# A change to a kernel

A Trainium2 kernel in raw Bass. Each change is traced through the code before it is run; then its result is given, and at the end why.

## The inputs

From the reference program:

~~~python
D_MODEL = 1024
BATCH = 1
SEQ = 256
DEPTH = 2
HEAD_DIM = 64
N_MIX_HEADS = D_MODEL // HEAD_DIM
CONV_WIDTH = D_MODEL // 4
CONV_GROUPS = CONV_WIDTH // HEAD_DIM
RET_HEADS = (N_MIX_HEADS - CONV_GROUPS) // 2
MOBA_HEADS = N_MIX_HEADS - CONV_GROUPS - RET_HEADS
RET_WIDTH = RET_HEADS * HEAD_DIM
MOBA_WIDTH = MOBA_HEADS * HEAD_DIM
IN_COLS = 4 * RET_WIDTH + 3 * MOBA_WIDTH + 3 * CONV_WIDTH
CONV_K = 3
RET_CHUNK = 128
MOBA_BLOCK = 256
MOBA_TOPK = 3
MOBA_Q_CHUNK = 16
REL_BUCKETS = 32
REL_MAX_DIST = 128
ROPE_BASE = 10000.0
D_FF = 256 * ((8 * D_MODEL // 3 + 255) // 256)
DN_ALPHA = (2.0 * DEPTH) ** 0.25
DN_BETA = (8.0 * DEPTH) ** -0.25
LN_EPS = 1e-5
F32 = jnp.float32
CTX_LEN = 256
GRID_W = 64
N_Q_HEADS = 8
N_KV_HEADS = 2
GQA_GROUP = N_Q_HEADS // N_KV_HEADS
Q_WIDTH = N_Q_HEADS * HEAD_DIM
KV_WIDTH = N_KV_HEADS * HEAD_DIM
CONV_WIDTH_2 = D_MODEL - Q_WIDTH
CONV_KERNEL = 31
IN_COLS_2 = Q_WIDTH + 2 * KV_WIDTH + 2 * CONV_WIDTH_2
Q_BLOCK = 128
def setup_inputs(seed=0):
    out = dict(first_inputs(seed))
    for name, value in second_inputs(seed + 1).items():
        if name != "x":
            out[name + "_2"] = value
    return out
def setup_inputs(seed=0):
    import zlib
    import numpy as np
    out = dict(_drawn_inputs(seed))
    spreads = {}
    factors = {'rel_bias': 3.522,
     'q_gain_2': 8.0,
     'k_gain_2': 8.0,
     'conv_b_2': 3.861,
     'ln_g_2': 4.602,
     'ln_b_2': 5.14,
     'beta_attn_2': 5.265,
     'beta_conv_2': 5.383,
     'final_g_2': 2.825}
    for name, (base, spread) in spreads.items():
        noise = np.random.default_rng([zlib.crc32(name.encode()), seed]).standard_normal(out[name].shape)
        drawn = base * np.exp(spread * noise) if base else spread * noise
        out[name] = __import__('jax').numpy.asarray(drawn.astype(out[name].dtype))
    for name, factor in factors.items():
        out[name] = (out[name] * factor).astype(out[name].dtype)
    return out
~~~

## The kernel

This version passes the check below. Parts that the changes do not touch are left out, as marked.

~~~python
from collections import namedtuple
from contextlib import ExitStack
import concourse.bass as bass
import numpy as np
from concourse import mybir
F32 = mybir.dt.float32
I32 = mybir.dt.int32
U32 = mybir.dt.uint32
ALU = mybir.AluOpType
ACT = mybir.ActivationFunctionType
AX = mybir.AxisListType.X
P = 128
D = 1024
S = 256
TT = S // P
DK = D // P
L = 2
HD = 64
# ... lines 19 to 29 left out
CW2, TAPS2 = 512, 31
HALO = TAPS2 // 2
QKV2 = QW + 2 * KVW
KV_WORDS = L * (KVH * S + S // P * KVW)
RMS_EPS = 1e-6
EH, EK, TOPK = 8, 128, 16
PICKS = EH * TOPK
N_EXP = EK * EK
LOW = -3.0e38
RING = 8
BESIDE = RING + TT
(SLOT_ROWS, SLOT_G, SLOT_PROJ, SLOT_KV, SLOT_W0B, SLOT_W1B, SLOT_W0A, SLOT_W1A,
 SLOT_W2A, SLOT_W2B, SLOT_W3A, SLOT_W3B) = range(12)
SLOT_FROM_TO = [(0, 72), (0, 76), (0, 76), (0, 76), (0, 256), (0, 256), (24, 256), (24, 256), (76, 256), (76, 256), (76, 256), (76, 256)]
SLOTS_OF_CHUNK = [(SLOT_W0A, SLOT_W0B), (SLOT_W1A,), (SLOT_W2A, SLOT_W2B), (SLOT_W3A, SLOT_W3B)]
PLACES = 8
Fetch = namedtuple("Fetch", ["slot", "place", "turn", "follows", "first"])
def ring_plan(n_rows):
    last, of_row, turns, in_place = [-1] * len(SLOT_FROM_TO), [], [0] * PLACES, [-1] * PLACES
    for n in range(n_rows):
        slot = min((i for i, (a, b) in enumerate(SLOT_FROM_TO) if a <= n < b), key=lambda i: (last[i], i))
        place = slot % PLACES
        of_row.append(Fetch(slot, place, turns[place], in_place[place], last[slot] < 0))
        last[slot] = in_place[place] = n
        turns[place] += 1
    return of_row, turns, last
ROW_AT, TURNS_TAKEN, LAST_USE = ring_plan(256)
NSCALE = 4
LEFT = 26
FOUND = [(0, 0, 1), (0, 1, 2)] + [(t, 2 * q, 2 * q + 2) for t in range(TT) for q in range(4) if t + q]
UPS = 3
# ... lines 61 to 67 stand in the diff
C_COS1, C_SIN1 = C_IOTA + 16, C_IOTA + 16 + TT * 32
C_COS2, C_SIN2 = C_SIN1 + TT * 32, C_SIN1 + 2 * TT * 32
C_END = C_SIN2 + TT * 32
PER_LAYER = ("inputs_loaded rows_loaded late_rows_loaded stored groups_done dve_step silu_ready gates_loaded stat_ready "
             "root_ready norm_ready xT_ready cols_ready proj_ready conv_in_ready rot_ready qkT_ready max_ready probs_ready "
             "probsT_ready ret_ready conv_ready conv_read pad_ready diag_ready act_in_ready act_out_ready merged_ready "
             "catT_ready mix_read y_scale_ready y_read h_ready picksT_ready keysT_ready score_read up_read conv_done "
             "gelu_done hidden_ready picks_ready rows_used gelu_ready coef_ready weights_spread scaled_rows_used scale_ready "
             "h_copied sums_added down_read").split()
Signals = namedtuple("Signals", ["weights_loaded", *PER_LAYER])
class Groups:
    def __init__(self):
        self.n, self.at = 0, {}
    def mark(self, *name):
        self.n += 1
        self.at[name] = self.n
        return 1
    def of(self, *name):
        return self.at[name]
class Banks:
    def __init__(self, pe, banks):
        self.pe, self.banks, self.i, self.read_out = pe, banks, 0, {}
    def take(self, sem, value):
        b = self.banks[self.i % len(self.banks)]
        self.i += 1
        self.hold(b, sem, value)
        return b
    def in_turn(self):
        n = len(self.banks)
        return [self.banks[(self.i + j) % n] for j in range(n)]
    def leave_out(self, b):
        self.banks, self.i = [x for x in self.in_turn() if x != b], 0
    def put_back(self, b):
        self.banks, self.i = [b] + self.in_turn(), 0
# ... lines 102 to 119 left out
def program(nc, A, out):
    with ExitStack() as ctx:
# ... lines 122 to 140 left out
        mod_loaded = [sem(f"mod_loaded{i}") for i in range(2)]
        mod_bias_loaded = sem("mod_bias_loaded")
# ... lines 143 to 155 left out
        layers = [layer_signals(l) for l in range(L)]
# ... lines 157 to 161 left out
        rel_dram = nc.dram_tensor("rel_dram", (MOBA_H, 2 * S - 1), F32, kind="Internal")
# ... lines 163 to 173 left out
        W = sbuf("W", [P, WS, WCOL])
        XT = sbuf("XT", [P, DK, S])
        CT = sbuf("CT", [P, DK, S])
# ... lines 177 to 186 left out
        SC = DOT[:].rearrange("p t n -> p (t n)").rearrange("p (k m) -> p k m", k=DK)
        XF = X[:].rearrange("p t d -> p (t d)")
        MODB = XF[0:1, 0:D]
# ... lines 190 to 193 left out
        KV = sbuf("KV", [P, 2 * D])
# ... lines 195 to 203 left out
        def wview(name, l, o, n):
            return A[name][:, D * o:D * (o + n)].rearrange("l (p k n) -> l p k n", p=P, k=DK)[l]
        def wslot(s, k, n):
            return W[:, s, 0:k * n].rearrange("p (k n) -> p k n", k=k)
# ... lines 208 to 214 left out
        def transposes(pe, s, banks, groups, name, src, n_k, sem_, base, width=P):
            for j in range(0, n_k, 2):
                b = banks.take(sem_, base + j // 2 + 1)
                for k in range(j, min(j + 2, n_k)):
                    for t in range(TT):
                        o = ((k - j) * TT + t) * P
                        ins = nc.tensor.transpose(PS[:, b, o:o + P], src(t, k), ident)
# ... lines 222 to 235 left out
        def first_load(sp, c, layer):
            if layer < L:
                name, n = "w_in", 512
                sp.dma_start(wslot(c, DK, n), wview(name, layer, c * 512, n)).then_inc(first_loaded[c], 16)
            else:
                name, o, n = CHUNKS2[c]
                sp.dma_start(wslot(c, DK, n), wview(name, layer - L, o, n)).then_inc(first_loaded[c], 16)
# ... lines 243 to 256 left out
            sp.dma_start(RAW[0:3 * FT, :], A["ffn_conv_w"].rearrange("l k (f p) -> l (k f) p", p=P)[l]).then_inc(raw_loaded, 16)
            sp.dma_start(RAW[3 * FT:3 * FT + 6, :], A["conv_w"].rearrange("l k (f p) -> l (k f) p", p=P)[l]).then_inc(raw_loaded, 16)
        def pair_slot(n):
            slot = ROW_AT[n].slot
            if slot < SLOT_W0B:
                return B["EARLY"][slot]
            i, half = {SLOT_W0B: (0, 1), SLOT_W1B: (1, 1), SLOT_W0A: (0, 0), SLOT_W1A: (1, 0),
                       SLOT_W2A: (2, 0), SLOT_W2B: (2, 1), SLOT_W3A: (3, 0), SLOT_W3B: (3, 1)}[slot]
            return W[:, i, half * 2 * D:(half + 1) * 2 * D]
        def u_of(n):
            return pair_slot(n)[:, 0:D]
        def v_of(n):
            return pair_slot(n)[:, D:2 * D]
        def pair_in(engine, l, n):
            place = ROW_AT[n].place
            engine.wait_ge(pair_landed[place], 16 * (l * TURNS_TAKEN[place] + ROW_AT[n].turn + 1))
        def beside_slot(l, n):
            i = (l * 2 * PICKS + n) % BESIDE
            return ROWS[:, i, :] if i < RING else ACC[:, i - RING, :]
        def beside_in(engine, l, n):
            n += l * 2 * PICKS
            engine.wait_ge(row_landed[n % BESIDE], 16 * (n // BESIDE + 1))
        def left_slot(i):
            return i if i < RING else 2 + (i - RING) % (RING - 2)
        def left_in(engine, i):
            slot = left_slot(i)
            beside = (L * 2 * PICKS - LEFT - 1 - slot) // BESIDE + 1
            engine.wait_ge(row_landed[slot], 16 * (beside + (1 if i < RING else 2 + (i - RING) // (RING - 2))))
        def left_fetch(i):
            m = PICKS - LEFT + i
            nc.gpsimd.indirect_dma_start(
                ROWS[:, left_slot(i), :], None, one_by_one, bass.IndirectOffsetOnAxis(IDXV[L - 1][:, m:m + 1], 0),
# ... lines 289 to 299 stand in the diff
            src = A["w_mod_2"][l, i * n:(i + 1) * n].rearrange("(p j k n) -> p j k n", p=P, j=MODP, k=DK)
            if g < MOD_FIRST:
# ... lines 302 to 315 stand in the diff
                    rows = slice(32 * j, 32 * j + 32)
                    if k < DK:
                        nc.tensor.matmul(PS[rows, b, 0:MODW], SC[:, k, :], mod_piece(g, j)[:, k, :], start=k == 0, stop=False,
                                         tile_position=(0, 32 * j))
                    else:
                        ins = nc.tensor.matmul(PS[rows, b, 0:MODW], ONE[:], mod_bias_row(g)[:, j * MODW:(j + 1) * MODW], start=False, stop=True,
                                               tile_position=(0, 32 * j))
            ins.then_inc(s.groups_done, groups.mark("mod", g))
            groups.at["mod", g, "bank"] = b
        def mod_act(act, s, groups, g):
            act.wait_ge(s.groups_done, groups.of("mod", g))
            if g >= 2:
                act.wait_ge(mod_stored[g % 2], 32 * (g // 2))
            nc.scalar.copy(MODS[:, g % 2, :], PS[:, groups.at["mod", g, "bank"], 0:MODW]).then_inc(mod_read, 1)
            act.wait_ge(mod_read, g + 1)
            l, i = divmod(g, MODS_N)
            for who in range(2):
                act.dma_start(mod_dram[l, who, i * D:(i + 1) * D].rearrange("(j n) -> j n", j=MODP), MODS[who:P:32, g % 2, :]
                              ).then_inc(mod_stored[g % 2], 16)
        def mod_stored_to(engine, g):
            engine.wait_ge(mod_stored[0], 32 * (g // 2 + 1))
            if g:
                engine.wait_ge(mod_stored[1], 32 * ((g + 1) // 2))
        GAIN = G[:, 0:2 * HD].rearrange("p (i d) -> p i d", i=2)
        MODR = G[0:16, 2 * HD:2 * HD + P]
        COLR = G[0:TAPS2 + 3, 2 * HD + P:2 * HD + P + CW2]
        LNR = G[:, 2 * HD + P + CW2:2 * HD + P + 3 * CW2].rearrange("p (i n) -> p i n", i=2)
        def stream_buffers(ph, latent):
            B = {}
            B["KTC"] = KV[:, 0:L * KVH * S].rearrange("p (l h s) -> p l h s", l=L, h=KVH)
            B["VC"] = KV[:, L * KVH * S:KV_WORDS].rearrange("p (l t n) -> p l t n", l=L, t=TT)
            B["QR"] = sbuf("QR", [P, TT, QW + 2 * KVW], at=ph)
# ... lines 348 to 358 left out
            B["PROJ2"] = sbuf("PROJ2", [P, 2 * D if latent else TT * QKV2], at=ph)
            B["PROJ"] = B["PROJ2"][:, 0:TT * QKV2].rearrange("p (t n) -> p t n", t=TT)
            B["COLC"] = sbuf("COLC", [P, CW2 // P, TAPS2 + 3], at=ph)
            B["MODC"] = sbuf("MODC", [P, 16], at=ph)
            B["ROW"] = [ACC[:, 0, :], ACC[:, 1, :], sbuf("ROW", [P, D], at=ph)[:]]
            AR = ROWS[:].rearrange("p k d -> p (k d)")
            B["U"] = AR[:, 0:2048].rearrange("p (j s) -> p j s", j=8)
            B["PAD"] = AR[:, 2048:2048 + 4 * (S + 2 * HALO)].rearrange("p (j s) -> p j s", j=4)
            B["PR"] = AR[:, 4096:5120].rearrange("p (i n) -> p i n", i=2)
            B["PT"] = AR[:, 5120:6144].rearrange("p (i n) -> p i n", i=2)
            B["T2"] = AR[:, 4096:4736].rearrange("p (t n) -> p t n", t=TT)
            B["Y"] = AR[:, 6144:7168].rearrange("p (t n) -> p t n", t=TT)
            B["O"] = AR[:, 7168:8192].rearrange("p (t n) -> p t n", t=TT)
            B["SC"] = [AR[:, 0:2048], AR[:, 2048:4096]]
            B["QPT"] = AR[:, 6144:8192].rearrange("p (t h s) -> p t h s", t=TT, h=EH)
            B["CAND"] = B["HOT"] = B["QR"][:].rearrange("p t n -> p (t n)")[:, 1024:1280] if latent else AR[:, 4096:6144]
            B["KPT"] = B["QR"][:].rearrange("p t n -> p (t n)")[:, 0:1024].rearrange("p (h k) -> p h k", h=EH)
            B["KEYS"] = B["PROJ2"][:, 0:1024]
            if latent:
                B["EARLY"] = [AR[:, 2 * D:4 * D], G[:, 0:2 * D], B["PROJ2"][:, 0:2 * D], KV[:, 0:2 * D]]
            B["TI"] = sbuf("TI", [P, 2 * EH, TOPK], U32, at=ph)
            B["TF"] = sbuf("TF", [P, 2 * EH, TOPK], at=ph)
            B["BV"] = sbuf("BV", [P, EH, TOPK], at=ph)
            B["BJ"] = sbuf("BJ", [P, EH, TOPK], U32, at=ph)
            B["J"] = sbuf("J", [P, 2, PICKS], U32, at=ph)
            B["JF"] = sbuf("JF", [P, 2, PICKS], at=ph)
            B["EI"] = sbuf("EI", [P, 2 + TT, PICKS], at=ph)
            return B
        HEADS = [[(0, 2), (2, 4), (4, 8)], [(0, 4), (4, 8)]]
        HEADS2 = [[(0, 1), (1, 2), (2, 4), (4, 6), (6, 8)], [(0, 2), (2, 4), (4, 6), (6, 8)]]
        def heads_up_to(heads, t, h):
# ... lines 390 to 396 stand in the diff
            for j in range(CW2 // P):
                nc.tensor.transpose(PS[:, b, j * 34:j * 34 + 34], COLR[:, j * P:(j + 1) * P], ident[0:34, 0:34])
            nc.tensor.transpose(PS[:, b, 136:152], MODR, ident[0:16, 0:16]).then_inc(s.groups_done, groups.mark("cols"))
            groups.at["cols", "bank"] = b
        def stream_pe_turn(pe, s, banks, groups, B, t):
            pe.wait_ge(s.norm_ready, t + 1)
            for j in range(2):
                b = banks.take(s.xT_ready, t * 2 + j + 1)
                for k in range(4):
                    o = (4 * j + k) * P
                    ins = nc.tensor.transpose(PS[:, b, k * P:(k + 1) * P], CT_tok(B)[:, t, o:o + P], ident)
                ins.then_inc(s.groups_done, groups.mark("xT", t, j))
                groups.at["xT", t, j, "bank"] = b
        PROJ2_ORDER = [(c, t) for t in range(TT) for c in range(2)]
        TURNS2 = {0: 0, 1: 1}
        def stream_pe_in(pe, s, banks, groups, B, beside=None, first=0, turned=0):
            for i, (c, t) in enumerate(PROJ2_ORDER):
                o, n = ((0, 512), (512, 256))[c]
                if i in TURNS2 and TURNS2[i] >= turned:
                    stream_pe_turn(pe, s, banks, groups, B, TURNS2[i])
                if c == 0:
                    pe.wait_ge(s.xT_ready, 2 * t + 2)
                if t == 0:
                    weights_in(pe, s, c, first)
                b = banks.take(s.proj_ready, i + 1)
                matmul_rows(pe, b, (0, n), lambda k: XT[:, k, t * P:(t + 1) * P],
                            lambda k: wslot(c, DK, n)[:, k, :], DK).then_inc(s.groups_done, groups.mark("proj", c, t))
                groups.at["proj", c, t, "bank"] = b
            for j in range(8):
                c = 2 + j // 4
                if j % 4 == 0:
                    weights_in(pe, s, c, first)
                b = banks.take(s.conv_in_ready, j + 1)
                matmul_rows(pe, b, (0, S), lambda k: wslot(c, DK, 512)[:, k, (j % 4) * P:(j % 4 + 1) * P],
                            lambda k: XT[:, k, :], DK).then_inc(s.groups_done, groups.mark("u", j))
# ... lines 432 to 437 left out
        def context_mixer_pe(pe, s, banks, groups, B, beside):
# ... lines 439 to 442 left out
            for i in range(n + 3):
# ... lines 444 to 458 left out
                if i in MOD_STEPS:
                    beside(banks, 1 + MOD_STEPS.index(i))
# ... lines 461 to 490 left out
            for t in range(TT):
                for c in range(2):
# ... lines 493 to 495 left out
                    matmul_rows(pe, b, (0, 512), lambda k: CT[:, 4 + k, t * P:(t + 1) * P],
                                lambda k: wslot(c, DK, 512)[:, 4 + k, :], 4).then_inc(s.groups_done, groups.mark("y", c, t))
# ... lines 498 to 509 left out
            for t in range(TT):
                for c in range(2):
                    b = banks.take(s.mix_read, t * 2 + c + 1)
                    matmul_rows(pe, b, (0, 512), lambda k: CT[:, k, t * P:(t + 1) * P],
                                lambda k: wslot(c, DK, 512)[:, k, :], 4).then_inc(s.groups_done, groups.mark("mix", c, t))
# ... lines 515 to 521 left out
        def peer_pe(pe, s, banks, groups, B, heads, first=0):
# ... lines 523 to 531 left out
            def queries(t, u, within=None):
# ... lines 533 to 536 left out
                groups.at["pq", t, u, "bank"] = b
                for h in range(h0, h1):
# ... lines 539 to 541 left out
                    ins = matmul_rows(pe, b, ((h - h0) * P, (h - h0 + 1) * P), lambda k: wslot(2 + j, DK, 512)[:, k, i * P:(i + 1) * P],
                                      lambda k: XT[:, k, t * P:(t + 1) * P], DK)
                    if within and h == h0:
                        within(t, u - 1)
                ins.then_inc(s.groups_done, groups.mark("pq", t, u))
# ... lines 547 to 562 left out
        def latent_mixer_pe(pe, s, banks, groups, B, first):
# ... lines 564 to 612 left out
            def product(name, t, c, sem, value):
# ... lines 614 to 618 left out
                matmul_rows(pe, b, (0, 512), lambda k: CT[:, k0 + k, t * P:(t + 1) * P],
                            lambda k: wslot(c, DK, 512)[:, k0 + k, :], 4).then_inc(s.groups_done, groups.mark("product", name, t, c))
# ... lines 621 to 697 left out
        def stream_sp(sp, s, groups, B, l, who, beside=None, first=0, left=False, before=None):
# ... lines 699 to 701 left out
            for c in range(0 if first else WS):
                name, o, n = CHUNKS2[c]
                sp.dma_start(wslot(c, DK, n), wview(name, l, o, n)).then_inc(s.weights_loaded[c], 16)
            def gates():
                for i in range(3):
                    sp.dma_start(B["ROW"][i], m[:, (2 + i) * D:(3 + i) * D].to_broadcast([P, D])).then_inc(s.gates_loaded, 16)
            def late_chunk(c):
                name, o, n = CHUNKS2[c]
                sp.dma_start(wslot(c % WS, DK, n), wview(name, l, o, n)).then_inc(s.weights_loaded[c % WS], 16)
            if beside:
                beside(late_chunk, gates)
            else:
# ... lines 714 to 718 left out
                for c in range(4, 8):
                    last = {4: ("proj", 0, 1), 5: ("proj", 1, 1), 6: ("u", 3), 7: ("u", 7)}[c]
                    sp.wait_ge(s.groups_done, groups.of(*last))
                    late_chunk(c)
# ... lines 723 to 746 left out
        def stream_act_in(act, s, groups, B, nk, beside=None, left=False, turned=0, rooted=0):
            bank = bank_for(act, s, groups)
            for i, (c, t) in enumerate(PROJ2_ORDER):
# ... lines 750 to 752 left out
                b = bank("proj", c, t)
# ... lines 754 to 772 left out
        def context_mixer_act(act, s, groups, B, beside):
# ... lines 774 to 782 left out
            for i in range(n + 2):
                if i - 1 in MOD_STEPS:
                    beside(1 + MOD_STEPS.index(i - 1))
# ... lines 786 to 828 left out
        def peer_act(act, s, groups, B, heads):
# ... lines 830 to 835 left out
            def queries_in(t, u):
                h0, h1 = heads[t][u]
                b = bank("pq", t, u)
# ... lines 839 to 953 left out
        def stream_pool(pool, s, groups, B, left=False):
# ... lines 955 to 967 left out
        def norm_steps(dve, s, link):
# ... lines 969 to 979 left out
            def sum_squares(src, width, n=TT):
                i = cur["stat"] % 2
                for t in range(n):
                    ins = nc.vector.tensor_tensor_reduce(PROD[:, 0:width], src(t), src(t), 1.0, 0.0, ALU.mult,
# ... lines 984 to 1005 left out
        def stream_dve_in(dve, s, link, norms, groups, B, SRC, l, latent, stage, left=False, turned=0):
# ... lines 1007 to 1035 left out
            if latent:
                cos, sin = angles(C_COS2), angles(C_SIN2)
                for a, b in ((0, 8), (8, 10)):
                    src = B["PROJ"][:, :, a * HD:b * HD].rearrange("p t (h d) -> p t h d", h=b - a)
                    q1, q2 = src[:, :, :, 0:32], src[:, :, :, 32:64]
# ... lines 1041 to 1044 left out
                    for half, (f1, f2, op) in enumerate(((cb, sb_, ALU.subtract), (sb_, cb, ALU.add))):
                        nc.vector.tensor_tensor(t1, q1, f1, ALU.mult)
                        link(nc.vector.tensor_tensor(t2, q2, f2, ALU.mult))
                        if a == 0:
                            dst = [B["QR"][:, :, 0:QW].rearrange("p t (h d) -> p t h d", h=n)[:, :, :, half * 32:half * 32 + 32]]
                        else:
                            dst = [kdst[:, :, :, c, half * 32:half * 32 + 32] for c in range(2)]
# ... lines 1052 to 1083 left out
        def context_mixer_dve(dve, s, link, norms, groups, B, SRC):
# ... lines 1085 to 1128 left out
            link(nc.vector.tensor_scalar(B["ROW"][2], B["ROW"][2], 1.0, None, ALU.add))
            for t in range(TT):
# ... lines 1131 to 1137 left out
                link(nc.vector.tensor_tensor(H[:, t, :], H[:, t, :], B["ROW"][0], ALU.mult))
# ... lines 1139 to 1141 left out
                link(nc.vector.scalar_tensor_tensor(H[:, t, :], SRC[:, t, :], r[:, 0:1], B["ROW"][2], ALU.mult, ALU.mult))
                nc.vector.tensor_tensor(H[:, t, :], H[:, t, :], B["ROW"][1], ALU.add).then_inc(s.h_ready, 1)
        def latent_mixer_dve(dve, s, link, norms, groups, B, SRC):
# ... lines 1145 to 1160 left out
            def squares(src, i, at):
                width = src.shape[-1]
                return nc.vector.tensor_tensor_reduce(PROD[:, 0:width], src, src, 1.0, 0.0, ALU.mult, ALU.add, st[:, i % 2, at:at + 1])
# ... lines 1164 to 1180 left out
            def scaled_h(t, i):
                r = inverse(i, 1)
                link(nc.vector.scalar_tensor_tensor(H[:, t, :], SRC[:, t, :], r[:, 0:1], B["ROW"][2], ALU.mult, ALU.mult))
            def shifted_h(t):
                nc.vector.tensor_tensor(H[:, t, :], H[:, t, :], B["ROW"][1], ALU.add).then_inc(s.h_ready, 1)
# ... lines 1186 to 1204 left out
            link(nc.vector.tensor_scalar(B["ROW"][2], B["ROW"][2], 1.0, None, ALU.add))
# ... lines 1206 to 1211 left out
            link(nc.vector.tensor_tensor(H[:, 0, :], H[:, 0, :], B["ROW"][0], ALU.mult))
# ... lines 1213 to 1227 left out
            def second_gate():
                dve.wait_ge(s.mix_read, 4)
                link(nc.vector.scalar_tensor_tensor(H[:, 1, :], H[:, 1, :], ri[:, 0, 1:2], B["ROW"][0], ALU.mult, ALU.mult))
# ... lines 1231 to 1237 left out
        def search_for(dve, s, link, B, heads, latent, silus):
            def best(vals, idx, src, these):
                for rnd in range(2):
                    o = slice(8 * rnd, 8 * rnd + 8)
                    for g in these:
                        ins = nc.vector.max(vals[:, g, o], src[:, g, :])
                    link(ins)
                    for g in these:
                        ins = nc.vector.max_index(idx[:, g, o], vals[:, g, o], src[:, g, :])
                    link(ins)
                    if rnd == 0:
                        for g in these:
                            ins = nc.vector.match_replace(src[:, g, :], vals[:, g, o], src[:, g, :], LOW)
# ... lines 1251 to 1319 left out
        with ExitStack() as ph:
            BC = stream_buffers(ph, False)
            CX = sbuf("CX", [P, TT, D], at=ph)
            of_context = Groups()
            AR = ROWS[:].rearrange("p k d -> p (k d)")
            ACCF, HF = (x[:].rearrange("p t d -> p (t d)") for x in (ACC, H))
            PIECES = [[AR[:, 0:2 * D], AR[:, 2 * D:4 * D], AR[:, 4 * D:6 * D], BC["QKT"][:]], [AR[:, 6 * D:8 * D], HF, KV[:], ACCF]]
            QRF, VF, EIF = (BC[name][:].rearrange("p t n -> p (t n)") for name in ("QR", "V", "EI"))
            SCR = BC["BV"][:].rearrange("p h k -> p (h k)")[0:16, :]
            SCS = BC["TF"][:].rearrange("p g k -> p (g k)")[0:16, 0:P]
            REL = BC["TV"][:].rearrange("p g k -> p (g k)")[0:REL_BUCKETS + 1, 0:MOBA_H]
            BUCK = EIF[0:REL_BUCKETS + 1, 0:2 * S - 1]
            RELT = VF[0:MOBA_H, 0:2 * S - 1]
            NB = 3 * P
            HANK = [BC["PROJ2"][:, h * NB:(h + 1) * NB] for h in range(4)] + [QRF[:, h * NB:(h + 1) * NB] for h in range(2)]
            BIASES = [BC["QKT"][:, h * NB:(h + 1) * NB] for h in range(5)] + [QRF[:, 2 * NB:3 * NB]]
            of_setup = Groups()
            def setup_pe(pe, banks):
                s, groups = layers[0], of_setup
                pe.wait_ge(consts_loaded, 16)
                pe.wait_ge(s.silu_ready, 1)
                b = banks.take(s.cols_ready, 1)
                nc.tensor.transpose(PS[:, b, 0:16], SCS, ident[0:16, 0:16]).then_inc(s.groups_done, groups.mark("sc"))
                groups.at["sc", "bank"] = b
                pe.wait_ge(s.rows_loaded, 2 * 16)
                pe.wait_ge(s.dve_step, 4)
                b = banks.take(act_step, 1)
                nc.tensor.matmul(PS[0:MOBA_H, b, 0:2 * S - 1], REL, BUCK, start=True, stop=True).then_inc(s.groups_done, groups.mark("rel"))
                groups.at["rel", "bank"] = b
                pe.wait_ge(s.cols_ready, 1)
                mod_pe(pe, s, banks, groups, 0)
                pe.wait_ge(s.late_rows_loaded, 12 * 16)
                for h in range(MOBA_H):
                    b = banks.take(s.score_read, h + 1)
                    nc.tensor.matmul(PS[:, b, 0:NB], flip, HANK[h], start=True, stop=True).then_inc(s.groups_done, groups.mark("bias", h))
                    groups.at["bias", h, "bank"] = b
                mod_pe(pe, s, banks, groups, 1)
            def setup_sp(sp):
                s = layers[0]
# ... lines 1359 to 1372 stand in the diff
                act.dma_start(BUCK, A["buckets"]).then_inc(s.rows_loaded, 16)
                act.wait_ge(s.inputs_loaded, 2 * 16)
                nc.scalar.activation(SCS, SCR, ACT.Silu).then_inc(s.silu_ready, 1)
                act.wait_ge(s.groups_done, groups.of("rel"))
                nc.scalar.copy(RELT, PS[0:MOBA_H, groups.at["rel", "bank"], 0:2 * S - 1]).then_inc(act_step, 1)
                act.wait_ge(act_step, 1)
                act.dma_start(rel_dram.ap(), RELT).then_inc(s.stored, 16)
                for t in range(TT):
                    root(act, layers[1], 1, t, 1.0 / D, 1)
                act.wait_ge(s.stored, 16)
                for h in range(MOBA_H):
                    for first, n, o in ((P, P, 0), (0, 2 * P, P)):
                        src = bass.AP(rel_dram, h * (2 * S - 1) + first, [[1, P], [1, n]])
                        act.dma_start(HANK[h][:, o:o + n], src).then_inc(s.late_rows_loaded, 16)
                mod_act(act, s, groups, 0)
                for h in range(MOBA_H):
# ... lines 1389 to 1395 stand in the diff
                act.dma_start(bias_dram[:, 5 * NB:6 * NB], BIASES[5]).then_inc(s.stored, 16)
            def setup_dve(dve):
                s, groups = layers[0], of_setup
                link = dve_chain(dve, s)
                link(nc.vector.memset(ONE[:], 1.0))
                link(nc.vector.memset(SC, 0.0))
                link(nc.vector.memset(REL[REL_BUCKETS:REL_BUCKETS + 1, :], 1.0))
                link(nc.vector.memset(eps[:, 0:1], LN_EPS))
                link(nc.vector.memset(eps[:, 1:2], RMS_EPS))
                link(nc.vector.memset(BASE[:], 0.0))
                dve.wait_ge(s.groups_done, groups.of("sc"))
                nc.vector.tensor_copy(SC[:, :, 0:2], PS[:, groups.at["sc", "bank"], 0:16].rearrange("p (w k) -> p k w", w=2)).then_inc(s.cols_ready, 1)
            def context_pe(pe):
                s, groups = layers[1], of_context
                banks = Banks(pe, [0, 1, 2, 3, 4, 5])
                setup_pe(pe, banks)
                for t in range(TT):
# ... lines 1413 to 1419 stand in the diff
                    mod_pe(pe, s, banks, groups, g)
            def context_sp(sp):
# ... lines 1422 to 1433 stand in the diff
                    sp.wait_ge(s.groups_done, groups.of("mod", MOD_FIRST + 1))
                    mod_bias(sp, MOD_FIRST + 2)
                    late_chunk(6)
                    late_chunk(7)
                    sp.wait_ge(s.groups_done, groups.of("mod", MOD_FIRST + 2))
                    late_chunk(4)
                    late_chunk(5)
                    mod_stored_to(sp, MOD_FIRST + 2)
                    gates()
                stream_sp(sp, s, groups, BC, 0, 1, beside, first=1)
                sp.wait_ge(s.groups_done, groups.of("mix", 1, TT - 1))
                mod_load(sp, MOD_FIRST + 4)
                sp.wait_ge(s.merged_ready, 1 + TT)
                sp.dma_start(cx_dram, CX[:].rearrange("p t d -> p (t d)")).then_inc(s.stored, 16)
                for g in range(MOD_FIRST + 3, L * MODS_N):
                    if g != MOD_FIRST + 4:
                        sp.wait_ge(s.groups_done, groups.of(*(("pq", TT - 1, 1) if g == MOD_FIRST + 3 else ("mod", g - 2))))
                        mod_load(sp, g)
                    sp.wait_ge(s.groups_done, groups.of("mod", g - 1))
                    mod_bias(sp, g)
                for c in (0, 1):
                    first_load(sp, c, 0)
                sp.wait_ge(s.groups_done, groups.of("mod", L * MODS_N - 1))
                mod_stored_to(sp, L * MODS_N - 1)
                raw_load(sp, 0)
                sp.dma_start(X[:], x_dram).then_inc(x_loaded, 16)
                for c in (2, 3):
                    first_load(sp, c, 0)
                sp.wait_ge(s.stored, 16)
# ... lines 1463 to 1469 stand in the diff
                context_mixer_act(act, s, groups, BC, beside)
                for g in range(MOD_FIRST + 3, L * MODS_N):
                    mod_act(act, s, groups, g)
                for t in range(TT):
                    softmax_act(act, s, BC, t, 0, EH, 1 + t + 1)
            def context_dve(dve):
                s, groups = layers[1], of_context
                setup_dve(dve)
                dve.wait_ge(consts_loaded, 16)
                dve.wait_ge(ctx_loaded, 16)
                link = dve_chain(dve, s)
                norms = norm_steps(dve, s, link)
                for t in range(TT):
                    stream_dve_stat(dve, norms, CX, t)
                    dve.wait_ge(s.stat_ready, t + 1)
                for t in range(TT):
                    stream_dve_norm(dve, s, norms, BC, CX, t)
                stream_dve_cols(dve, s, groups, BC)
                dve.wait_ge(layers[0].stored, 3 * 16)
                stream_dve_in(dve, s, link, norms, groups, BC, CX, 0, False, 0, turned=TT)
                context_mixer_dve(dve, s, link, norms, groups, BC, CX)
                search_keys, search_pairs, softmax_tail = search_for(dve, s, link, BC, HEADS, False, 1)
                for t in range(TT):
                    for h0, h1 in HEADS[t]:
                        search_keys(t, h0, h1)
                    search_pairs(t, 0, EH)
                for t in range(TT):
                    softmax_tail(t, 0, EH, t)
            def context_pool(pool):
                s, groups = layers[1], of_context
                pool.wait_ge(consts_loaded, 16)
                stream_pool(pool, s, groups, BC)
# ... lines 1502 to 1505 left out
        with ExitStack() as ph:
            PROJ = sbuf("PROJ1", [P, TT, QKV1], at=ph)
# ... lines 1508 to 1538 left out
            def up_half(i, half):
                s, o = (2 + half, 2) if i % UPS == 0 else (UPS - 1 - i % UPS, 2 * half)
                return W[:, s, o * D:o * D + DK * 2 * P].rearrange("p (k n) -> p k n", k=DK)
# ... lines 1542 to 1552 left out
            def first_pe(pe):
                for l in range(L):
# ... lines 1555 to 1567 left out
                    for i, (c, t) in enumerate(PROJ_ORDER):
# ... lines 1569 to 1585 left out
                        matmul_rows(pe, b, (0, n), lambda k: XT[:, k, t * P:(t + 1) * P],
                                    lambda k: wslot(c % WS, DK, n)[:, k, :], DK).then_inc(
                            s.groups_done, groups.mark("proj", c, t))
                        groups.at["proj", c, t, "bank"] = b
                    for j in range(6):
# ... lines 1591 to 1595 left out
                        matmul_rows(pe, b, (0, S), lambda k: wslot(c % WS, DK, n)[:, k, (j % 4) * P:(j % 4 + 1) * P],
                                    lambda k: XT[:, k, :], DK).then_inc(s.groups_done, groups.mark("u", j))
# ... lines 1598 to 1655 left out
                    for t in range(TT):
                        for c in range(2):
# ... lines 1658 to 1660 left out
                            matmul_rows(pe, b, (0, 512), lambda k: CT[:, k, t * P:(t + 1) * P],
                                        lambda k: wslot(c, DK, 512)[:, k, :], DK).then_inc(
# ... lines 1663 to 1679 left out
                    def up(i, r):
# ... lines 1681 to 1684 left out
                        for half in range(2):
                            for j in range(2):
                                for k in range(DK):
                                    ins = nc.tensor.matmul(PS[:, 2 * r + half, j * S:(j + 1) * S], up_half(i, half)[:, k, j * P:(j + 1) * P],
                                                           XT[:, k, :], start=(k == 0), stop=(k == DK - 1))
                            ins.then_inc(s.groups_done, groups.mark("up", i, half))
# ... lines 1691 to 1707 left out
            def first_sp(sp):
                for l in range(L):
# ... lines 1710 to 1717 left out
                    def load(c):
                        name, o, n = ("w_in", *IN_CH[c]) if c < 8 else ("w_out", (c - 8) * 512, 512)
                        sp.dma_start(wslot(c % WS, DK, n), wview(name, l, o, n)).then_inc(s.weights_loaded[c % WS], 16)
                    last = [("proj", c, 1) for c in range(NPC)]
# ... lines 1722 to 1729 left out
                    up_v = A["w_up"].rearrange("l (f h p k n) -> l f h p k n", h=2, p=P, k=DK, n=2 * P)[l]
                    down_v = A["w_down"].rearrange("l (f p j n) -> l f p j n", p=P, j=2, n=D)[l]
                    def load_up(i):
                        for half in range(2):
                            sp.dma_start(up_half(i, half), up_v[i, half]).then_inc(up_loaded[i % UPS], 16)
# ... lines 1735 to 1771 left out
            def first_act(act):
# ... lines 1773 to 1784 left out
                for l in range(L):
# ... lines 1786 to 1791 left out
                    for i, (c, t) in enumerate(PROJ_ORDER):
# ... lines 1793 to 1795 left out
                        b = bank(l, "proj", c, t)
# ... lines 1797 to 1849 left out
            def first_dve(dve):
# ... lines 1851 to 1853 left out
                for l in range(L):
# ... lines 1855 to 1884 left out
                    for half, (f1, f2, op) in enumerate(((cos, sin, ALU.subtract), (sin, cos, ALU.add))):
                        nc.vector.tensor_tensor(T1, qk[:, :, :, 0:32], f1, ALU.mult)
                        link(nc.vector.tensor_tensor(T2, qk[:, :, :, 32:64], f2, ALU.mult))
                        ins = nc.vector.tensor_tensor(qr[:, :, :, half * 32:half * 32 + 32], T1, T2, op)
                        if half == 0:
# ... lines 1890 to 2044 left out
        AR = ROWS[:].rearrange("p k d -> p (k d)")
# ... lines 2046 to 2056 left out
        def keys_pe_rows(pe, s, banks, groups):
            pe.wait_ge(s.norm_ready, 2 * TT)
            transposes(pe, s, banks, groups, "kxT", lambda t, k: KS[:, t, k * P:(k + 1) * P], DK, s.xT_ready, 8)
        def keys_pe_proj(pe, s, banks, groups):
            pe.wait_ge(s.xT_ready, 12)
            for t in range(TT):
                b = banks.take(s.proj_ready, 4 + t + 1)
                matmul_rows(pe, b, (0, 2 * KVW), lambda k: XT[:, k, t * P:(t + 1) * P], lambda k: KW[:, k, :], DK).then_inc(
# ... lines 2065 to 2069 left out
        def keys_sp(sp, s, B):
            sp.wait_ge(s.picks_ready, TT * EH)
            sp.wait_ge(s.stored, 16)
            for dst, src in ((KX, cx_dram.rearrange("p (t d) -> p t d", t=TT)), (KS, cs_dram.rearrange("t p d -> p t d")),
# ... lines 2074 to 2077 left out
                sp.dma_start(dst, src).then_inc(keys_loaded, 16)
        def keys_act_rows(act, s, groups, B):
            act.wait_ge(s.cols_ready, 2)
            for j in range(DK // 2):
# ... lines 2082 to 2134 left out
        with ExitStack() as ph:
# ... lines 2136 to 2187 left out
            def latent_sp(sp):
                for l in range(L):
# ... lines 2190 to 2198 left out
                    sp.dma_start(B["ROW"][2], mod_dram[l][0:1, 5 * D:6 * D].to_broadcast([P, D])).then_inc(s.rows_loaded, 16)
# ... lines 2200 to 2267 left out
            def latent_dve(dve):
# ... lines 2269 to 2273 left out
                for l in range(L):
# ... lines 2275 to 2282 left out
                    def onto_stream(t):
# ... lines 2284 to 2286 left out
                        link(nc.vector.tensor_tensor(ACC[:, t, :], sums, B["ROW"][2], ALU.mult))
# ... lines 2288 to 2325 left out
            def latent_pool(pool):
                for l in range(L):
                    s, groups = layers[l], of_layer[l]
                    stream_pool(pool, s, groups, B, left=l == 0)
                    free = {SLOT_ROWS: [(s.conv_ready, 2)], SLOT_G: [(s.rot_ready, 1), (s.act_in_ready, TT)],
# ... lines 2331 to 2333 left out
                            **{i: [(s.groups_done, groups.of("pq", 1, 1))] for i in (SLOT_W2A, SLOT_W2B)},
                            **{i: [(s.groups_done, groups.of("pq", 1, 3))] for i in (SLOT_W3A, SLOT_W3B)}}
# ... lines 2336 to 2410 left out
def by_chunk(a, widths):
    k = a.reshape(L, DK, P, a.shape[-1]).transpose(0, 2, 1, 3)
    o = np.cumsum([0, *widths])
    return np.concatenate([k[..., b:b + n].reshape(L, -1) for b, n in zip(o, widths)], axis=1)
def chunked(given):
    w = {n: by_chunk(given[n], [512] * (given[n].shape[-1] // 512)) for n in ("w_out", "w_o_2", "peer_wq_2")}
    mod = given["w_mod_2"].reshape(L, DK, P, MODS_N, MODP, MODW)
    w["w_mod_2"] = mod.transpose(0, 3, 2, 4, 1, 5).reshape(L, -1)
    w["w_in"] = by_chunk(given["w_in"], [512] * (QKV1 // 512) + [QKV1 % 512, 512, 256])
    w["w_in_2"] = by_chunk(given["w_in_2"], [512, 256, 512, 512])
    up = given["w_up"].reshape(L, DK, P, 2, FT // 2, 2 * P)
# ... lines 2422 to 2446 left out
~~~

## The check

Each version is built for the chip and then run in the instruction-level simulator with its race detector on. The run must end, and the outputs must be finite and agree with the reference within bounds. A version can fail by a data race, a semaphore race, a deadlock, NaN or inf, wrong values, a read of memory that it has not written, or a refusal by the build. The simulator fills memory that was never written with NaN and refuses most reads of bytes that still belong to an earlier tile. The race detector takes semaphore waits and drains, with what follows from them, as order. Queue order serves between TensorE's matmuls and transposes, except in the row-tile case below; on another engine it does not order a compute instruction's write after an earlier compute instruction's read, whatever the distance. It also counts as data races, when nothing orders them, two engines on one PSUM bank and 32-partition quadrant, reads included; two matmuls from different row tiles of one tiling mode into one bank and quadrant; and two Pool instructions in which different Q7 cores both read or both write the same 16 partitions, the cores being counted from each operand's start partition. A wait on an engine's compute instruction covers its earlier compute instructions. Most reads of SBUF or PSUM bytes last written under another tensor's name are refused, padding included.

## Change 1, to the kernel above

~~~diff
--- before.py
+++ after.py
@@ -61,7 +61,7 @@
 WS = 4
 WCOL = 4096
 MODS_N, MODP, MODW = 6, 4, D // 4
-MOD_FIRST = 2
+MOD_SETUP, MOD_FIRST = 2, 3
 PAIRED_ROWS = [(0, 4, TOPK), (4, TOPK, 4)]
 PAIRED = sum((a1 - a0) * nb for a0, a1, nb in PAIRED_ROWS)
 C_ID, C_FLIP, C_IOTA = 0, P, 2 * P
@@ -289,11 +289,11 @@
             ).then_inc(row_landed[left_slot(i)], 16)
         def mod_piece(g, j):
             if g < MOD_FIRST:
-                return PIECES[g][j].rearrange("p (k n) -> p k n", k=DK)
-            half = W[:, 2 * (g % 2):2 * (g % 2) + 2, :].rearrange("p s n -> p (s n)").rearrange("p (j k n) -> p j k n", j=MODP, k=DK)
+                return PIECES[min(g, 1)][j].rearrange("p (k n) -> p k n", k=DK)
+            half = W[:, 2 * ((g + 1) % 2):2 * ((g + 1) % 2) + 2, :].rearrange("p s n -> p (s n)").rearrange("p (j k n) -> p j k n", j=MODP, k=DK)
             return half[:, j]
         def mod_bias_row(g):
-            return BC["ROW"][2][0:1, :] if g == MOD_FIRST - 1 else MODB
+            return BC["ROW"][2][0:1, :] if g == MOD_SETUP - 1 else MODB
         def mod_load(sp, g):
             l, i = divmod(g, MODS_N)
             n = P * D * D // P
@@ -302,14 +302,14 @@
                 for j in range(MODP):
                     sp.dma_start(mod_piece(g, j), src[:, j]).then_inc(mod_loaded[g % 2], 16)
             else:
-                half = W[:, 2 * (g % 2):2 * (g % 2) + 2, :].rearrange("p s n -> p (s n)").rearrange("p (j k n) -> p j k n", j=MODP, k=DK)
+                half = W[:, 2 * ((g + 1) % 2):2 * ((g + 1) % 2) + 2, :].rearrange("p s n -> p (s n)").rearrange("p (j k n) -> p j k n", j=MODP, k=DK)
                 sp.dma_start(half, src).then_inc(mod_loaded[g % 2], 16)
         def mod_bias(sp, g):
             l, i = divmod(g, MODS_N)
             sp.dma_start(mod_bias_row(g), A["b_mod_2"][l:l + 1, i * D:(i + 1) * D]).then_inc(mod_bias_loaded, 16)
         def mod_pe(pe, s, banks, groups, g):
-            pe.wait_ge(mod_loaded[g % 2], 16 * (MODP + g // 2))
-            pe.wait_ge(mod_bias_loaded, 16 * max(g + 1, MOD_FIRST))
+            pe.wait_ge(mod_loaded[g % 2], 16 * sum(MODP if i < MOD_FIRST else 1 for i in range(g % 2, g + 1, 2)))
+            pe.wait_ge(mod_bias_loaded, 16 * max(g + 1, MOD_SETUP))
             b = banks.take(mod_read, g + 1)
             for k in range(DK + 1):
                 for j in range(MODP):
@@ -390,7 +390,7 @@
             return sum(len(heads[i]) for i in range(t)) + sum(h0 < h for h0, _ in heads[t])
         CAT_ORDER = [("O", 0), ("Y", 0), ("Y", 1), ("O", 1)]
         CONV_STEP = 12
-        MOD_STEPS = (4, 10)
+        MOD_STEPS = (3, 7, 11)
         def stream_pe_cols(pe, s, banks, groups, stage):
             pe.wait_ge(small_loaded, 16 * 5 * (stage + 1))
             b = banks.take(s.cols_ready, 1)
@@ -1359,14 +1359,17 @@
                 sp.dma_start(SCR[0:8, :], A["c_2"].rearrange("o (k p) -> (o k) p", p=P)).then_inc(s.inputs_loaded, 16)
                 sp.dma_start(SCR[8:16, :], A["c_ctx_2"].rearrange("(k p) -> k p", p=P)).then_inc(s.inputs_loaded, 16)
                 sp.dma_start(C[:], A["consts"]).then_inc(consts_loaded, 16)
-                for g in range(MOD_FIRST):
+                for g in range(MOD_SETUP):
                     mod_bias(sp, g)
                 sp.dma_start(CX[:], ctx_dram).then_inc(ctx_loaded, 16)
-                for g in range(MOD_FIRST):
+                for g in range(MOD_SETUP):
                     mod_load(sp, g)
                 small_rows(sp, 0)
                 for c in range(WS):
                     first_load(sp, c, L)
+                sp.wait_ge(s.groups_done, of_setup.of("mod", MOD_SETUP - 1))
+                mod_bias(sp, MOD_SETUP)
+                mod_load(sp, MOD_SETUP)
             def setup_act(act):
                 s, groups = layers[0], of_setup
                 act.dma_start(REL[0:REL_BUCKETS, :], A["rel_bias"]).then_inc(s.rows_loaded, 16)
@@ -1389,7 +1392,7 @@
                     act.wait_ge(s.groups_done, groups.of("bias", h))
                     nc.scalar.copy(BIASES[h], PS[:, groups.at["bias", h, "bank"], 0:NB]).then_inc(s.score_read, 1)
                 mod_act(act, s, groups, 1)
-                mod_stored_to(act, MOD_FIRST - 1)
+                mod_stored_to(act, MOD_SETUP - 1)
                 mod_rows(act, 0, 1)
                 act.wait_ge(s.score_read, MOBA_H)
                 act.dma_start(bias_dram[:, 0:5 * NB], BC["QKT"][:, 0:5 * NB]).then_inc(s.stored, 16)
@@ -1413,7 +1416,7 @@
                     stream_pe_turn(pe, s, banks, groups, BC, t)
                 stream_pe_cols(pe, s, banks, groups, 0)
                 def beside(banks, i):
-                    mod_pe(pe, s, banks, groups, MOD_FIRST + i)
+                    mod_pe(pe, s, banks, groups, MOD_SETUP + i)
                 stream_pe_in(pe, s, banks, groups, BC, beside, first=1, turned=TT)
                 context_mixer_pe(pe, s, banks, groups, BC, beside)
                 for g in range(MOD_FIRST + 3, L * MODS_N):
@@ -1422,12 +1425,12 @@
                 s, groups = layers[1], of_context
                 setup_sp(sp)
                 def beside(late_chunk, gates):
-                    sp.wait_ge(layers[0].groups_done, of_setup.of("mod", MOD_FIRST - 1))
-                    mod_bias(sp, MOD_FIRST)
                     sp.wait_ge(s.groups_done, groups.of("proj", 1, 1))
                     mod_load(sp, MOD_FIRST)
                     sp.wait_ge(s.groups_done, groups.of("u", 7))
                     mod_load(sp, MOD_FIRST + 1)
+                    sp.wait_ge(s.groups_done, groups.of("mod", MOD_SETUP))
+                    mod_bias(sp, MOD_FIRST)
                     sp.wait_ge(s.groups_done, groups.of("mod", MOD_FIRST))
                     mod_bias(sp, MOD_FIRST + 1)
                     mod_load(sp, MOD_FIRST + 2)
@@ -1463,7 +1466,7 @@
             def context_act(act):
                 s, groups = layers[1], of_context
                 def beside(i):
-                    mod_act(act, s, groups, MOD_FIRST + i)
+                    mod_act(act, s, groups, MOD_SETUP + i)
                 setup_act(act)
                 stream_act_in(act, s, groups, BC, S, beside, rooted=TT)
                 act.wait_ge(consts_loaded, 16)
~~~

### Trace

1. Hunks in order.
 - Constants: `MOD_SETUP, MOD_FIRST = 2, 3`.
 - `mod_piece`, `mod_load`: group 2 moves to `PIECES[1]` (AR 6D:8D, H, KV, ACC). For g >= 3 the W half becomes `2 * ((g + 1) % 2)`.
 - `mod_bias_row`: g = 1 keeps `ROW[2]`, all others use MODB.
 - `mod_pe`: new counts on `mod_loaded[g % 2]`; the count on `mod_bias_loaded` is as before by value.
 - `MOD_STEPS` becomes (3, 7, 11).
 - `setup_sp`: waits for mod 1, then bias 2 and load 2.
 - `setup_act`: `mod_stored_to(act, 1)`, as before by value.
 - `context_pe` and `context_act`: `beside(i)` is group 2 + i.
 - `context_sp`: load 3 after proj(1,1), load 4 after u 7, then a wait for mod 2 and bias 3.

2. Counts in `mod_pe`. Groups 0 and 1 wait for 64. Group 2 sums i = 0, 2: 8 DMAs, 128. Group 3 sums i = 1, 3: 5 DMAs, 80. Group 4 waits for 144, group 5 for 96, group 11 for 16 * 9 = 144. Loads 0 and 2 give 128 on `mod_loaded[0]`, and load 4 gives 144. The totals agree with what `mod_load` posts.

3. Bias row. Does bias 2 overwrite MODB while group 0 reads it? `sp.wait_ge(s.groups_done, of_setup.of("mod", MOD_SETUP - 1))` covers mod 0 and mod 1 on TensorE. Bias 3 follows the wait for mod 2, bias 4 follows mod 3, bias 5 follows mod 4. Only one is in flight after the first two, and those two are waited for together with 32. Closed.

4. Load 2 into `PIECES[1]`. Mod 1 was its reader, and the same wait for mod 1 precedes `mod_load(sp, MOD_SETUP)`. The gates go into ACC only after `mod_stored_to(sp, MOD_FIRST + 2)`, which is group 5. That call waits for 96 on both stores, so groups 2, 3 and 4, which the gates read, are in DRAM. When KV and H are next written in the context stream is in lines left out; nothing printed shows a conflict.

5. W slots during the mixer. Load 3: (3+1)%2 = 0, slots 0 and 1, after proj(1,1), the last reader of chunks 0 and 1. Load 4: (4+1)%2 = 1, slots 2 and 3, after u 7. Load 5: slots 0 and 1, after mod 3. `late_chunk(6)` and `late_chunk(7)` go to slots 2 and 3 after mod 4; chunks 4 and 5 go to slots 0 and 1 after mod 5. The data in W is ordered here.

6. Semaphores for those loads. `mod_loaded` is split by parity. Formerly SP issued load 2 (semaphore 0) and load 3 (semaphore 1), then waited for mod 2 before load 4 (semaphore 0 again). Now the sequence is:
 - setup: load 2, four DMAs, 64 on `mod_loaded[0]`;
 - after proj(1,1): load 3, on `mod_loaded[1]`;
 - `sp.wait_ge(s.groups_done, groups.of("u", 7))`, then `mod_load(sp, MOD_FIRST + 1)`: load 4, 16 on `mod_loaded[0]`;
 - only then `sp.wait_ge(s.groups_done, groups.of("mod", MOD_SETUP))`.
 Mod 2 waits for `mod_loaded[0] >= 128`. Is anything ordering load 4 after that wait? The SP wait is on u 7, which covers TensorE instructions up to u 7 and no later one. The call of `beside(banks, 0)` is in lines left out, in `stream_pe_in` or just after it. The SP order, in both versions, takes u 7 first and mod 2 afterwards, which fits a call after the u loop. With it there, load 4 can be in flight while mod 2 still waits.

7. Consequence. Up to 16 increments of load 4 can land while some of load 2's 64 are missing: 64 + 48 + 16 = 128 satisfies the wait with one piece of group 2 incomplete. The Trainium skill's DMA page says that two DMAs in flight on one semaphore can fill each other's count, and that completion is not FIFO per issuing engine. Load 2 being issued much earlier does not order its completion. This is a wait that different increments can meet.

8. `MOD_STEPS`. TensorE runs groups 3, 4, 5 at i = 3, 7, 11 and ScalarE at i - 1 = 3, 7, 11, in the same order. The value of n is left out. `mod_act(2)` waits for `mod_stored[0] >= 32`, given by group 0. Each matmul group has its loads issued without needing a later step: mod 3 needs bias 3, issued after mod 2. No cycle is visible.

9. Later loop, g = 6 to 11. Load 7 goes early, after mix(1,1): (7+1)%2 = 0, slots 0 and 1. Load 6 goes after pq(1,1), to slots 2 and 3. Loads 8 and 10 use slots 2 and 3, after mod 6 and mod 8. Loads 9 and 11 use slots 0 and 1, after mod 7 and mod 9. Parity semaphores are clean here, since g is loaded only after mod g - 2.

10. End of the loop. The last trip, g = 11, waits for mod 9, loads slots 0 and 1, waits for mod 10 and issues bias 11. Next, unchanged: `for c in (0, 1): first_load(sp, c, 0)`, before the wait for mod 11. `wslot(0, ...)` and `wslot(1, ...)` are W slots 0 and 1, the very half holding group 11. Formerly 11 % 2 = 1 put it in slots 2 and 3, whose `first_load` follows the wait for mod 11. So these DMAs overwrite weights that mod 11 still has to read, with no order: a data race on printed lines alone.

11. Weighing. Two faults stand. The unordered overwrite of W slots 0 and 1 at the end of the context stream is certain from printed lines. The shared `mod_loaded[0]` count by loads 2 and 4 rests on the placement of `beside(banks, 0)`, which the SP order makes very probable, and it comes far earlier: around u 7 of the context stream, before the mixer. The split of `mod_loaded` by parity served to keep such loads apart, and here the split no longer does. The forecast is a semaphore race first, with the data race as the close alternative.

Verdict before the run: it fails with a semaphore race (chance of passing: 3 in 100).

### Result

The version failed with a semaphore race.

~~~text
SemaphoreRace: SP (I-6680) increments semaphore 132:mod_loaded0 from 128 to 144 and is not ordered after PE (I-291)'s wait for it >= 128, which can be met by SP (I-6673) (incremented it to 80), SP (I-6674) (incremented it to 96), SP (I-6675) (incremented it to 112), SP (I-6676) (incremented it to 128) and also by SP (I-6674) (incremented it to 96), SP (I-6675) (incremented it to 112), SP (I-6676) (incremented it to 128) and this update: on hardware the wait may pass after either.
~~~

## Trying a fix

Steps 6 and 7 found it: I-6673 to I-6676 are load 2, I-6680 load 4, I-291 mod 2's wait for 128. Load 4 has to follow mod 2, whose wait already stands one line lower. Step 10's overwrite needs the final halves exchanged.

~~~diff
--- before.py
+++ after.py
@@ -1429,6 +1429,6 @@
                     mod_load(sp, MOD_FIRST)
                     sp.wait_ge(s.groups_done, groups.of("u", 7))
+                    sp.wait_ge(s.groups_done, groups.of("mod", MOD_SETUP))
                     mod_load(sp, MOD_FIRST + 1)
-                    sp.wait_ge(s.groups_done, groups.of("mod", MOD_SETUP))
                     mod_bias(sp, MOD_FIRST)
                     sp.wait_ge(s.groups_done, groups.of("mod", MOD_FIRST))
@@ -1455,5 +1455,5 @@
                     sp.wait_ge(s.groups_done, groups.of("mod", g - 1))
                     mod_bias(sp, g)
-                for c in (0, 1):
+                for c in (2, 3):
                     first_load(sp, c, 0)
                 sp.wait_ge(s.groups_done, groups.of("mod", L * MODS_N - 1))
@@ -1461,5 +1461,5 @@
                 raw_load(sp, 0)
                 sp.dma_start(X[:], x_dram).then_inc(x_loaded, 16)
-                for c in (2, 3):
+                for c in (0, 1):
                     first_load(sp, c, 0)
                 sp.wait_ge(s.stored, 16)
~~~

Load 4 now follows mod 2 and so its wait for 128; mod 2 needs only load 2 and bias 2, both issued earlier, so no cycle arises. At the end, slots 2 and 3 are free after mod 10, and slots 0 and 1 after mod 11. No count changes. The remaining risk is a left-out writer of `KV`, `H` or AR 6D:8D that now meets group 2. A pass is more likely than not. Chance of passing: 73 in 100.

The patched version passed the check.

The pass confirms that load 4, ordered after mod 2 as the first hunk has it, ends the semaphore race; it was not run on a chip. That is a cure. It gives up issuing load 4 after u 7 without waiting for mod 2; a semaphore of its own for group 2 could keep that place, which was not tried. Load 3 keeps its early place. The exchange of halves was not tested alone: it rests on the printed lines, and no run reported the overwrite.

## Why change 1 failed

An increment that a wait did not count is safe when it is ordered after the wait, or after the increments that the wait counted. Before the change, SP's wait for mod 2 stood in front of load 4 and gave the first order. Change 1 gives load 4 neither: SP waits for u 7 before it, and neither for mod 2 nor for the completion of load 2.

A chip is exposed too: the skill's DMA rule lets group 2 multiply with weights that have not landed. How often that happens is not run.

The trace in hindsight. Steps 6 and 7 decided it and hold.

Step 6 leaned on a guess about where `beside(banks, 0)` is called, since those lines are left out; the message settles that load 4's increment is not ordered after the wait.

Step 10's second fault stands on the printed lines, but no run reported it: the first run stopped earlier, and the patched version exchanges the halves. The first writers of KV and H after group 2, left open in step 4, and the value of n, left open in step 8, stay in left-out lines; the check of the patched version found no fault with them.

To carry over. When a prefetch is moved earlier, list the loads on its semaphore in issue order, and check that each later load is ordered after the consumer's wait for the earlier one, or after the increments which that wait counts. Where buffer parity flips, recheck the last user against the next phase's first loads.
